# A change to a kernel

A Trainium2 kernel in raw Bass. Each change is traced through the code before it is run; then its result is given, and at the end why.

## The inputs

From the reference program:

~~~python
D_MODEL = 1024
BATCH = 1
SEQ = 1024
DEPTH = 1
MIX_WIDTH = D_MODEL
ATT_WIDTH = MIX_WIDTH // 2
RNN_WIDTH = MIX_WIDTH - ATT_WIDTH
N_ATT_HEADS = 4
ATT_HEAD_DIM = ATT_WIDTH // N_ATT_HEADS
QK_DIM = ATT_HEAD_DIM // 2
N_RNN_BLOCKS = 8
RNN_BLOCK = RNN_WIDTH // N_RNN_BLOCKS
CONV_WIDTH = 4
LRU_C = 8.0
N_GROUPS = 4
EXPERTS_PER_GROUP = 8
N_EXPERTS = N_GROUPS * EXPERTS_PER_GROUP
TOP_K = 2
EXPERT_FF = D_MODEL // 2
Q_BLOCK = 128
MOE_CHUNK = 128
NORM_EPS = 1e-6
HEAD_NORM_EPS = 1e-5
IN_COLS = 3 * ATT_WIDTH + 2 * RNN_WIDTH
kernel_name = 'hymba_diffattn_rglru_hiermoe'
_drawn_inputs = setup_inputs
def setup_inputs(seed: int = 0) -> dict:
    key = jax.random.key(seed)
    ks = jax.random.split(key, 24)
    f32 = jnp.float32
    nrm = lambda k, shape, scale: jax.random.normal(k, shape, f32) * scale
    u = jax.random.uniform(ks[12], (DEPTH, RNN_WIDTH), f32, 0.9, 0.999)
    sa = u ** (1.0 / LRU_C)
    return {
        'x': jax.random.normal(ks[0], (BATCH, SEQ, D_MODEL), f32),
        'mix_norm_w': 1.0 + nrm(ks[1], (DEPTH, D_MODEL), 0.02),
        'w_in': nrm(ks[2], (DEPTH, D_MODEL, IN_COLS), D_MODEL ** -0.5),
        'lambda_q1': nrm(ks[3], (DEPTH, QK_DIM), 0.1),
        'lambda_k1': nrm(ks[4], (DEPTH, QK_DIM), 0.1),
        'lambda_q2': nrm(ks[5], (DEPTH, QK_DIM), 0.1),
        'lambda_k2': nrm(ks[6], (DEPTH, QK_DIM), 0.1),
        'head_norm_w': 1.0 + nrm(ks[7], (DEPTH, ATT_HEAD_DIM), 0.02),
        'conv_w': nrm(ks[8], (DEPTH, CONV_WIDTH, RNN_WIDTH), CONV_WIDTH ** -0.5),
        'conv_b': nrm(ks[9], (DEPTH, RNN_WIDTH), 0.01),
        'w_rgate': nrm(ks[10], (DEPTH, N_RNN_BLOCKS, RNN_BLOCK, RNN_BLOCK), RNN_BLOCK ** -0.5),
        'b_rgate': nrm(ks[11], (DEPTH, RNN_WIDTH), 0.01),
        'w_igate': nrm(ks[13], (DEPTH, N_RNN_BLOCKS, RNN_BLOCK, RNN_BLOCK), RNN_BLOCK ** -0.5),
        'b_igate': nrm(ks[14], (DEPTH, RNN_WIDTH), 0.01),
        'lru_lambda': jnp.log(sa) - jnp.log1p(-sa),
        'w_out': nrm(ks[15], (DEPTH, MIX_WIDTH, D_MODEL), MIX_WIDTH ** -0.5),
        'ffn_norm_w': 1.0 + nrm(ks[16], (DEPTH, D_MODEL), 0.02),
        'w_router_group': nrm(ks[17], (DEPTH, D_MODEL, N_GROUPS), D_MODEL ** -0.5),
        'b_router_group': nrm(ks[18], (DEPTH, N_GROUPS), 0.01),
        'w_router_expert': nrm(ks[19], (DEPTH, D_MODEL, N_EXPERTS), D_MODEL ** -0.5),
        'b_router_expert': nrm(ks[20], (DEPTH, N_EXPERTS), 0.01),
        'w_exp_gate': nrm(ks[21], (DEPTH, N_EXPERTS, D_MODEL, EXPERT_FF), D_MODEL ** -0.5),
        'w_exp_up': nrm(ks[22], (DEPTH, N_EXPERTS, D_MODEL, EXPERT_FF), D_MODEL ** -0.5),
        'w_exp_down': nrm(ks[23], (DEPTH, N_EXPERTS, EXPERT_FF, D_MODEL), EXPERT_FF ** -0.5),
        'final_norm_w': 1.0 + nrm(jax.random.fold_in(key, 99), (D_MODEL,), 0.02),
    }
def setup_inputs(seed=0):
    import zlib
    import numpy as np
    out = dict(_drawn_inputs(seed))
    spreads = {}
    factors = {'lambda_q2': 35.024,
     'b_rgate': 35.199,
     'b_igate': 33.283,
     'b_router_group': 3.235,
     'b_router_expert': 4.45,
     'final_norm_w': 8.156}
    for name, (base, spread) in spreads.items():
        noise = np.random.default_rng([zlib.crc32(name.encode()), seed]).standard_normal(out[name].shape)
        drawn = base * np.exp(spread * noise) if base else spread * noise
        out[name] = __import__('jax').numpy.asarray(drawn.astype(out[name].dtype))
    for name, factor in factors.items():
        out[name] = (out[name] * factor).astype(out[name].dtype)
    return out
~~~

## The kernel

This version passes the check below. Parts that the changes do not touch are left out, as marked.

~~~python
from contextlib import ExitStack
import concourse.bass as bass
from concourse import mybir
P = 128
F32 = mybir.dt.float32
F32R = mybir.dt.float32r
I32 = mybir.dt.int32
U32 = mybir.dt.uint32
ALU = mybir.AluOpType
ACT = mybir.ActivationFunctionType
AX = mybir.AxisListType
SEQ = 1024
D = 1024
KT = D // P
TT = SEQ // P
# ... lines 16 to 18 left out
QK = 64
# ... lines 20 to 33 left out
        self.eng, self.sem, self.n, self.i, self.per, self.mark = eng, sem, 0, None, 0, 0
# ... lines 35 to 57 left out
def project_and_recur(nc, io, persist):
    mixT, qkvT, ident = persist["mixT"], persist["qkvT"], persist["ident"]
    with ExitStack() as ctx:
        sb = lambda name, shape, dt=F32: ctx.enter_context(nc.sbuf_tensor(name, shape, dt))
        sem = lambda name: ctx.enter_context(nc.semaphore(name))
# ... lines 63 to 74 left out
        stat = sb("stat", [P, 3, TT])
# ... lines 76 to 78 left out
        junk, xn_sb, norm_w = tmp[0:2], tmp[2:4], tmp[4]
# ... lines 80 to 82 left out
        norm_w_in = sem("norm_w_in")
# ... lines 84 to 92 left out
        root_ready = sem("root_ready")
# ... lines 94 to 116 left out
        def _(sp):
            for c in range(2):
                sp.dma_start(x_sb(c), io["x"][0][c * P:(c + 1) * P, :]).then_inc(x_in[c], 16)
            sp.dma_start(norm_w[:, :], io["mix_norm_w"][0].partition_broadcast(P)).then_inc(norm_w_in, 16)
# ... lines 121 to 141 left out
        def _(pool):
# ... lines 143 to 148 left out
            for g, src in enumerate((io["w_rgate"], io["w_igate"])):
# ... lines 150 to 158 left out
        def _(act):
            link = Link(act, act_own)
            act.wait_ge(ident0, 3)
            def square(i, c):
                act.wait_ge(x_in[c], i * 16 + 16)
                link(act.activation(junk[c][:, :], x_sb(i * 2 + c), ACT.Square,
                                    accum_out=stat[:, 0, span(i * 2 + c, 1)]))
                act.activation(stat[:, 1, span(i * 2 + c, 1)], stat[:, 0, span(i * 2 + c, 1)], ACT.Sqrt,
                               bias=eps[:, 0:1], scale=1.0 / D).then_inc(root_ready, 1)
            def high(i, c):
                act.wait_ge(turned, i * 2 + (c + 3))
                act.activation(hT_hi[:, :, span(i * 2 * P + c * P, P)],
                               ps_t[c][:, :, :].rearrange("p a (k n) -> p (a k) n", n=P), ACT.Copy).then_inc(hi_out, 1)
            def split_high(n, c):
# ... lines 173 to 175 left out
                act.activation(w_hi[:, c % 2], w_raw[:, c // 2, :, (c % 2) * P:(c % 2 + 1) * P],
                               ACT.Copy).then_inc(w_hi_ready, 1)
            def evacuate(n, dst, c):
                act.wait_ge(proj_done, n + 3)
                act.activation(dst, ps[c % 2][:, :, :].rearrange("p a n -> p (a n)"), ACT.Copy).then_inc(proj_out, 1)
            def gates(i, c):
# ... lines 182 to 188 left out
                act.activation(t_sb[:, :], r_sb[:, :], ACT.Tanh, scale=soft[:, 6, bass.ds(t, 1)]).then_inc(tanh_ready, 1)
                act.activation(a_sb[:, :], r_sb[:, :], ACT.Exp, scale=soft[:, 7, bass.ds(t, 1)]).then_inc(tanh_ready, 1)
# ... lines 191 to 193 left out
            square(0, 0)
            square(0, 1)
            with act.Fori(0, TT // 2 - 1) as i:
                link.loop(i, 2)
                for c in range(2):
                    high(i, c)
                    square(i + 1, c)
# ... lines 201 to 205 left out
            act.activation(soft[:, 2, :], soft[:, 1, :], ACT.Exp, scale=-1.0).then_inc(exp_ready, 1)
# ... lines 207 to 224 left out
            for c in range(4):
                if c < 3:
                    split_high((17 + c, 16 * 5), c + 1)
                if c == 3:
                    act.wait_ge(lru_done, CT + 1)
                    act.activation(q_parts[:, 0], qkvT[:, 0], ACT.Copy).then_inc(hi_out, 1)
                    act.activation(k_parts[:, 0], qkvT[:, 4], ACT.Copy).then_inc(hi_out, 1)
                evacuate(16 + c, qkvT[:, 8 + c], c)
        @block.vector
        def _(dve):
            link = Link(dve, dve_own)
            dve.sem_inc(w_free, 2)
            dve.sem_inc(lru_done, 1)
            def scale(i, c):
                dve.wait_ge(root_ready, i * 2 + (c + 1))
                link(dve.reciprocal(stat[:, 2, span(i * 2 + c, 1)], stat[:, 1, span(i * 2 + c, 1)]))
                dve.wait_ge(turned, i * 2 + (c + 1))
                dve.scalar_tensor_tensor(out=xn_sb[c][:, :], in0=x_sb(i * 2 + c),
                                         scalar=stat[:, 2, span(i * 2 + c, 1)],
                                         in1=norm_w[:, :], op0=ALU.mult, op1=ALU.mult).then_inc(xn_ready, 1)
# ... lines 245 to 249 left out
            dve.wait_ge(norm_w_in, 16)
            scale(0, 0)
            scale(0, 1)
            with dve.Fori(0, TT // 2 - 1) as i:
                link.loop(i, 2)
                for c in range(2):
                    scale(i + 1, c)
                    low(i, c)
            link.end(TT // 2 - 1)
            def split_low(n, c):
# ... lines 260 to 263 left out
                if c % 2 == 1:
                    dve.wait_ge(w_lo_ready, n)
                    dve.sem_inc(w_free, 1)
            def convolve(t):
                x_t = mixT[:, bass.ds(t + 4, 1)].rearrange("p o n -> p (o n)")
                link(dve.tensor_scalar(conv_x[:, :], x_t, chan[:, bass.ds(t + 12, 1)], chan[:, bass.ds(t + 16, 1)],
                                       ALU.mult, ALU.add))
                for back in (1, 2, 3):
                    link(dve.scalar_tensor_tensor(
                        out=conv_x[:, back:], in0=mixT[:, bass.ds(t + 4, 1), 0:SEQ - back].rearrange("p o n -> p (o n)"),
                        scalar=chan[:, bass.ds(t + 4 * (3 - back), 1)],
                        in1=conv_x[:, back:], op0=ALU.mult, op1=ALU.add))
                dve.sem_inc(conv_ready, 1)
            def recur(t):
                dve.wait_ge(tanh_ready, t * 2 + 2)
                link(dve.tensor_tensor(r_sb[:, :], a_sb[:, :], a_sb[:, :], ALU.mult))
                dve.scalar_tensor_tensor(out=t_sb[:, :], in0=r_sb[:, :], scalar=1.0, in1=t_sb[:, :],
                                         op0=ALU.add, op1=ALU.mult).then_inc(ratio_ready, 1)
# ... lines 282 to 284 left out
                link(dve.tensor_tensor_scan(r_sb[:, :], a_sb[:, :], i_sb[:, :], 0.0, ALU.mult, ALU.add))
# ... lines 286 to 299 left out
            link(dve.tensor_scalar(soft[:, 3, :], soft[:, 2, :], 2.0, None, ALU.add))
            link(dve.reciprocal(soft[:, 3, :], soft[:, 3, :]))
# ... lines 302 to 304 left out
            for odd in range(17, 2, -2):
                link(dve.scalar_tensor_tensor(out=soft[:, 5, :], in0=soft[:, 5, :], scalar=1.0 / odd,
                                              in1=soft[:, 4, :], op0=ALU.add, op1=ALU.mult))
            link(dve.scalar_tensor_tensor(out=soft[:, 5, :], in0=soft[:, 5, :], scalar=1.0, in1=soft[:, 3, :],
                                          op0=ALU.add, op1=ALU.mult))
            link(dve.scalar_tensor_tensor(out=soft[:, 5, :], in0=soft[:, 5, :], scalar=2.0, in1=soft[:, 0, :],
                                          op0=ALU.mult, op1=ALU.add))
# ... lines 312 to 330 left out
            for n, parts in enumerate((q_parts, k_parts)):
# ... lines 332 to 334 left out
        def _(pe):
            for free, n in ((turned, 2), (lo_out, 2), (proj_done, 2), (proj_out, 2), (gates_done, 1), (gates_read, 1)):
                pe.sem_inc(free, n)
# ... lines 338 to 380 left out
def attend(nc, io, persist):
    mixT, qkvT, ident, head_ss = (persist[n] for n in ("mixT", "qkvT", "ident", "head_ss"))
    with ExitStack() as ctx:
        sb = lambda name, shape, dt=F32: ctx.enter_context(nc.sbuf_tensor(name, shape, dt))
        sem = lambda name: ctx.enter_context(nc.semaphore(name))
# ... lines 386 to 389 left out
        v_nat = sb("v_nat", [P, HEADS, TT, DH])
        bias8 = sb("bias8", [P, SEQ])
        prob = sb("prob", [P, 4, 2, SEQ])
        attT = sb("attT", [P, 2, SEQ])
        junk = sb("junk", [P, 2, DH])
        lam_in = sb("lam_in", [P, 4, QK])
        lam = sb("lam", [P, 8])
        row_max = sb("row_max", [P, TT, 2])
        neg_max = sb("neg_max", [P, TT, 2])
        row_sum = sb("row_sum", [P, TT, 2])
        inv_sum = sb("inv_sum", [P, TT, 2])
        coef = sb("coef", [P, TT])
        ps_s = [ctx.enter_context(nc.psum_tensor(f"ps_s{c}", [P, SEQ], F32)) for c in range(2)]
        ps_t = ctx.enter_context(nc.psum_tensor("ps_t", [P, SEQ], F32))
        ps_o = [ctx.enter_context(nc.psum_tensor(f"ps_o{n}", [P, HALF], F32)) for n in range(2)]
        lam_loaded = sem("lam_loaded")
        lam_sums = sem("lam_sums")
        lam_exp = sem("lam_exp")
        pool_own = sem("pool_own")
        bias_ready = sem("bias_ready")
        v_ready = sem("v_ready")
        qk_high = sem("qk_high")
        qk_split = sem("qk_split")
        qk_in = [sem(f"qk_in{n}") for n in range(3)]
        scores_done = sem("scores_done")
        scores_read = sem("scores_read")
        max_ready = sem("max_ready")
        exp_done = sem("exp_done")
        att_ready = sem("att_ready")
        turned = sem("turned")
        turned_out = sem("turned_out")
        pv_done = sem("pv_done")
        out_scaled = sem("out_scaled")
        out_squared = sem("out_squared")
        dve_own = sem("dve_own2")
        dve_seen = sem("dve_seen")
        block = ctx.enter_context(nc.Block("attend"))
        loads = [(0, TT // 2, slice(HALF, SEQ), True, True), (1, TT - 1, slice(P, HALF), False, True),
                 (1, TT, slice(0, P), False, True), (2, TT, slice(0, HALF), True, False)]
        dmas = [8, 8, 4]
        width = [(TT - s) * P for s in range(TT)]
        tile_of = [TT - 1 - s for s in range(TT)]
        def pipeline(eng, emit, link=None, per=0):
            for s in range(TT):
                emit(0, s)
            with eng.Fori(1, HEADS - 1) as h:
                if link:
                    link.loop(h - 1, per)
                for s in range(TT):
                    emit(h, s)
            if link:
                link.end(HEADS - 2)
            for s in range(TT):
                emit(HEADS - 1, s)
            for s in range(4):
                emit(HEADS, s)
        def behind(h, s, k):
            head, e = (h, s - k) if s >= k else (h - 1, s - k + TT)
            return None if isinstance(h, int) and not 0 <= head < HEADS else (h * TT + (s - k), head, e)
        def last(h):
            return isinstance(h, int) and h >= HEADS - 1
        def turn_number(h, s):
            return h * (TT + 1) + (s - 1 if s == 0 or isinstance(h, int) and h == HEADS else s)
        def v_number(h):
            return 1 if isinstance(h, int) and h == 0 else h * (TT + 1)
        def tile(tensor, n):
# ... lines 456 to 463 stand in the diff
                    for row in range(2):
                        dst = slice(QK * row, QK * row + QK)
                        if want_k:
                            sp.dma_start(kk[dst, :, c, cols].bitcast(F32), k_parts[src, :, cols].bitcast(F32)
                                         ).then_inc(qk_in[n], 16)
                        if want_q:
                            sp.dma_start(qq[dst, c, cols].bitcast(F32), q_parts[src, row, cols].bitcast(F32)
# ... lines 471 to 476 stand in the diff
                    sp.wait_ge(scores_done, h * TT + (used - TT))
                    arrange(n, cols, want_q, want_k)
            sp.dma_start(qkvT[:, 0:KT], io["w_out"][0].rearrange("(k p) n -> p k n", p=P)).then_inc(persist["wout_in"], 16)
        @block.gpsimd
        def _(pool):
            pool.iota(bias8[:, :], [[8, SEQ]], base=-8 * (SEQ - P), channel_multiplier=-8,
                      allow_small_or_imprecise_dtypes=True).then_inc(pool_own, 1)
            pool.wait_ge(pool_own, 1)
            pool.affine_select(out=bias8[:, :], in_=bias8[:, :], compare_op=ALU.is_ge, fill=-BIG,
                               base=SEQ - P, pattern=[[-1, SEQ]], channel_multiplier=1).then_inc(pool_own, 1)
            pool.wait_ge(pool_own, 2)
            with pool.Fori(0, HEADS) as h:
                pool.wait_ge(scores_read, h * TT + 1)
                pool.sem_inc(pool_own, 1)
                pool.tensor_scalar(bias8[:, :], bias8[:, :], 2.0 ** (-8.0 / HEADS), 1.0,
                                   ALU.mult, ALU.mult).then_inc(bias_ready, 1)
                pool.tensor_copy(vT[:, :], tile(qkvT, h + 8)).then_inc(v_ready, 1)
        @block.scalar
        def _(act):
            act.wait_ge(lam_sums, 2)
            act.activation(lam[:, 2:4], lam[:, 0:2], ACT.Exp).then_inc(lam_exp, 1)
            def split(h):
                act.wait_ge(qk_in[2], h * (16 * dmas[2]))
                act.activation(q_parts[:, 0], tile(qkvT, h), ACT.Copy).then_inc(qk_high, 1)
                act.activation(k_parts[:, 0], tile(qkvT, h + 4), ACT.Copy).then_inc(qk_high, 1)
            def emit(h, s):
                if s == 1 and not (isinstance(h, int) and h == HEADS):
                    act.wait_ge(turned, v_number(h))
                    act.activation(v_nat[:, span(h, 1)].rearrange("p o k n -> p (o k) n"),
                                   ps_t[:, :].rearrange("p (k n) -> p k n", n=P), ACT.Copy).then_inc(turned_out, 1)
                if at := behind(h, s, 2):
                    n, head, e = at
                    act.wait_ge(turned, turn_number(h, s))
                    act.wait_ge(pv_done, n + 1)
                    act.activation(attT[:, e % 2, 0:width[e]], ps_t[:, 0:width[e]], ACT.Copy).then_inc(turned_out, 1)
                if at := behind(h, s, 0):
                    n, head, e = at
                    act.wait_ge(max_ready, n + 1)
                    for c in range(2):
                        ins = act.activation(prob[:, e % 4, c, 0:width[e]], prob[:, e % 4, c, 0:width[e]], ACT.Exp,
                                             bias=neg_max[:, e, c:c + 1], scale=QK ** -0.5,
                                             accum_out=row_sum[:, e, c:c + 1])
                    ins.then_inc(exp_done, 1)
                if s == 2 and not last(h):
                    split(h + 1)
                if at := behind(h, s, 4):
                    n, head, e = at
                    act.wait_ge(out_scaled, n + 1)
                    act.activation(junk[:, e % 2], ps_o[e % 2][:, 0:DH], ACT.Square, scale=inv_sum[:, e, 0:1],
                                   accum_out=head_ss[:, span(head * TT + tile_of[e], 1)]).then_inc(out_squared, 1)
            act.sem_inc(qk_high, 2)
            pipeline(act, emit)
        @block.vector
# ... lines 530 to 535 stand in the diff
                                         ALU.mult, ALU.add, lam[:, n:n + 1]).then_inc(lam_sums, 1)
            dve.wait_ge(lam_exp, 1)
            link(dve.tensor_tensor(lam[:, 4:5], lam[:, 3:4], lam[:, 2:3], ALU.subtract))
            link(dve.tensor_scalar(lam[:, 5:6], lam[:, 4:5], -LAM_INIT, None, ALU.add))
            def split(h):
                dve.wait_ge(qk_high, h * 2 + 2)
                dve.tensor_tensor(q_parts[:, 1], tile(qkvT, h), q_parts[:, 0].bitcast(F32), ALU.subtract).then_inc(qk_split, 1)
                dve.tensor_tensor(k_parts[:, 1], tile(qkvT, h + 4), k_parts[:, 0].bitcast(F32), ALU.subtract).then_inc(qk_split, 1)
            def emit(h, s):
                if at := behind(h, s, 0):
                    n, head, e = at
                    if s == 0:
                        dve.wait_ge(bias_ready, h + 1)
                    dve.wait_ge(scores_done, n + 1)
                    dve.sem_inc(dve_seen, 1)
                    b = bias8[:, SEQ - width[e]:SEQ]
                    dve.tensor_tensor_reduce(prob[:, e % 4, 0, 0:width[e]], ps_s[0][:, 0:width[e]], b, 1.0, -3e38,
                                             ALU.add, ALU.max, row_max[:, e, 0:1])
                    link(dve.tensor_tensor_reduce(prob[:, e % 4, 1, 0:width[e]], ps_s[1][:, 0:width[e]], b, 1.0,
                                                  -3e38, ALU.add, ALU.max, row_max[:, e, 1:2]))
                    dve.sem_inc(scores_read, 1)
                    dve.tensor_scalar(neg_max[:, e, :], row_max[:, e, :], -(QK ** -0.5), None,
                                      ALU.mult).then_inc(max_ready, 1)
                if at := behind(h, s, 1):
                    n, head, e = at
                    dve.wait_ge(exp_done, n + 1)
                    link(dve.reciprocal(inv_sum[:, e, :], row_sum[:, e, :]))
                    link(dve.scalar_tensor_tensor(out=coef[:, e:e + 1], in0=row_sum[:, e, 0:1], scalar=lam[:, 5:6],
                                                  in1=inv_sum[:, e, 1:2], op0=ALU.mult, op1=ALU.mult))
                    dve.scalar_tensor_tensor(out=prob[:, e % 4, 0, 0:width[e]], in0=prob[:, e % 4, 1, 0:width[e]],
                                             scalar=coef[:, e:e + 1], in1=prob[:, e % 4, 0, 0:width[e]],
                                             op0=ALU.mult, op1=ALU.add).then_inc(att_ready, 1)
                if s == 2 and not last(h):
                    split(h + 1)
                if at := behind(h, s, 4):
                    n, head, e = at
                    dve.wait_ge(pv_done, n + 3)
# ... lines 573 to 579 stand in the diff
            for free, n in ((turned_out, 1), (pv_done, 2), (out_squared, 2)):
                pe.sem_inc(free, n)
            for n in range(1, 3):
                pe.sem_inc(qk_in[n], 16 * dmas[n])
            def scores(h, s):
                if s == 0:
                    for n in range(2):
                        pe.wait_ge(qk_in[n], h * (16 * dmas[n]) + 16 * dmas[n])
                if s == TT // 2:
                    pe.wait_ge(qk_in[2], h * (16 * dmas[2]) + 16 * dmas[2])
                pe.wait_ge(scores_read, h * TT + (s + 1))
                qt = slice(tile_of[s] * P, tile_of[s] * P + P)
                for c in range(2):
                    for part in range(2):
                        for lo in range(0, width[s], HALF):
                            cols = slice(lo, min(lo + HALF, width[s]))
                            mm = pe.matmul(ps_s[c][:, cols], qq[:, c, qt], kk[:, part, c, cols], start=part == 0,
                                           stop=part == 1)
                mm.then_inc(scores_done, 1)
            def emit(h, s):
                if behind(h, s, 0):
                    scores(h, s)
                if s == 1 and not (isinstance(h, int) and h == HEADS):
                    pe.wait_ge(turned_out, v_number(h))
                    pe.wait_ge(v_ready, h + 1)
                    for k in range(TT):
                        mm = pe.transpose(ps_t[:, k * P:(k + 1) * P], vT[:, k * P:(k + 1) * P], ident[:, :])
                    mm.then_inc(turned, 1)
                if at := behind(h, s, 2):
                    n, head, e = at
                    pe.wait_ge(att_ready, n + 1)
                    pe.wait_ge(turned_out, turn_number(h, s))
                    for k in range(TT - e):
                        mm = pe.transpose(ps_t[:, k * P:(k + 1) * P], prob[:, e % 4, 0, k * P:(k + 1) * P], ident[:, :])
                    mm.then_inc(turned, 1)
                if at := behind(h, s, 3):
                    n, head, e = at
                    pe.wait_ge(turned_out, (turn_number(h, s - 1) if s else turn_number(h - 1, TT - 1)) + 1)
                    pe.wait_ge(out_squared, n + 1)
                    for k in range(TT - e):
                        mm = pe.matmul(ps_o[e % 2][:, 0:DH], attT[:, e % 2, k * P:(k + 1) * P],
                                       v_nat[:, span(head, 1), k, :].rearrange("p o n -> p (o n)"),
                                       start=k == 0, stop=k == TT - e - 1)
                    mm.then_inc(pv_done, 1)
            pipeline(pe, emit)
def stage(a, b, k):
    n, half, par = a * 2 + (b - k), a + (b - k) // 2, (b - k) % 2
    return None if isinstance(a, int) and not 0 <= n < TT else (n, half, par)
def tile_steps(eng, emit, link=None, per=0):
    for b in (-1, 0, 1):
        emit(0, b)
    with eng.Fori(0, 2) as i:
        if link:
            link.loop(i, per)
        emit(i, 2)
        emit(i, 3)
    if link:
        link.end(2)
    for b in (6, 7, 8, 9):
        emit(0, b)
def need(eng, sem, value):
    if not isinstance(value, int) or value > 0:
        eng.wait_ge(sem, value)
def mix_out(nc, io, persist):
    mixT, ident, head_ss, logits = (persist[n] for n in ("mixT", "ident", "head_ss", "logits"))
    with ExitStack() as ctx:
        sb = lambda name, shape, dt=F32: ctx.enter_context(nc.sbuf_tensor(name, shape, dt))
        sem = lambda name: ctx.enter_context(nc.semaphore(name))
# ... lines 648 to 655 left out
        x2_sb = sb("x2_sb", [P, 2, D])
        norm_w = sb("ffn_w", [P, D])
# ... lines 658 to 661 left out
        stat = sb("stat3", [P, 3, TT])
# ... lines 663 to 680 left out
        root_ready = sem("root3_ready")
# ... lines 682 to 691 left out
        def _(sp):
            sp.dma_start(head_w[:, :], io["head_norm_w"][0].partition_broadcast(P)).then_inc(small_in, 16)
            sp.dma_start(norm_w[:, :], io["ffn_norm_w"][0].partition_broadcast(P)).then_inc(small_in, 16)
            sp.dma_start(w_rt[:, :, 0:NG], io["w_router_group"][0].rearrange("(k p) n -> p k n", p=P)).then_inc(small_in, 16)
            sp.dma_start(w_rt[:, :, NG:], io["w_router_expert"][0].rearrange("(k p) n -> p k n", p=P)).then_inc(small_in, 16)
            sp.dma_start(b_rt[:, 0:NG], io["b_router_group"][0].partition_broadcast(P)).then_inc(small_in, 16)
            sp.dma_start(b_rt[:, NG:], io["b_router_expert"][0].partition_broadcast(P)).then_inc(small_in, 16)
            def emit(a, b):
                if at := stage(a, b, -1):
                    n, half, par = at
                    need(sp, x2_ready, n - 1)
                    sp.dma_start(x_sb[:, par], io["x"][0][span(n * P, P), :]).then_inc(x_in[par], 16)
                if at := stage(a, b, 1):
                    n, half, par = at
                    sp.wait_ge(x2_ready, n + 1)
                    sp.dma_start(persist["x2_d"][span(n * P, P), :], x2_sb[:, par]).then_inc(x2_out[par], 16)
# ... lines 708 to 719 left out
        def _(act):
            link = Link(act, act_own)
            act.wait_ge(eps_set, 2)
            act.activation(head_r[:, :], head_ss[:, :], ACT.Sqrt, bias=eps[:, 0:1], scale=1.0 / DH).then_inc(head_root, 1)
            def emit(a, b):
                if at := stage(a, b, -1):
                    n, half, par = at
                    need(act, y_done, n - 1)
                    act.wait_ge(c_turned, n + 1)
                    act.activation(c_hi[:, par, 0:4], ps_c[par][:, :].rearrange("p (k n) -> p k n", n=P),
                                   ACT.Copy).then_inc(c_high, 1)
                    act.activation(c_hi[:, par, 4:8], mixT[:, 0:4, span(n * P, P)], ACT.Copy).then_inc(c_high, 1)
                if isinstance(a, int) and b == -1:
                    act.wait_ge(persist["wout_in"], 16)
                    for k in k_order:
                        act.activation(wout_hi[:, k], wout_raw[:, k], ACT.Copy).then_inc(wout_high, 1)
                if at := stage(a, b, 0):
                    n, half, par = at
                    act.wait_ge(x2_ready, n + 1)
                    need(act, hn_out[par], half * 32)
                    need(act, hn_turned, n - 1)
                    link(act.activation(hn_sb[:, par], x2_sb[:, par], ACT.Square, accum_out=stat[:, 0, span(n, 1)]))
                    act.activation(stat[:, 1, span(n, 1)], stat[:, 0, span(n, 1)], ACT.Sqrt, bias=eps[:, 1:2],
                                   scale=1.0 / D).then_inc(root_ready, 1)
                if at := stage(a, b, 1):
# ... lines 745 to 747 left out
                    act.activation(hnT[:, par], ps_h[:, :].rearrange("p (k n) -> p k n", n=P), ACT.Copy).then_inc(hnT_ready, 1)
            tile_steps(act, emit, link, 2)
        @block.vector
        def _(dve):
            link = Link(dve, dve_own)
            dve.sem_inc(logits_ready, 1)
            dve.sem_inc(routed, 1)
# ... lines 755 to 757 left out
            link(dve.reciprocal(head_r[:, :], head_r[:, :]))
            def emit(a, b):
                if at := stage(a, b, -1):
                    n, half, par = at
                    need(dve, c_turned, n - 1)
# ... lines 763 to 773 left out
                if isinstance(a, int) and b == -1:
                    for j, k in enumerate(k_order):
# ... lines 776 to 778 left out
                if at := stage(a, b, 0):
# ... lines 780 to 782 left out
                    need(dve, x2_out[par], half * 16)
                    dve.tensor_tensor(x2_sb[:, par], ps_y[par][:, :], x_sb[:, par], ALU.add).then_inc(x2_ready, 1)
                    dve.wait_ge(root_ready, n + 1)
                    link(dve.reciprocal(stat[:, 2, span(n, 1)], stat[:, 1, span(n, 1)]))
                    dve.scalar_tensor_tensor(out=hn_sb[:, par], in0=x2_sb[:, par], scalar=stat[:, 2, span(n, 1)],
                                             in1=norm_w[:, :], op0=ALU.mult, op1=ALU.mult).then_inc(hn_ready, 1)
                if at := stage(a, b, 2):
                    n, half, par = at
                    dve.wait_ge(routed, n + 2)
                    dve.tensor_tensor(logits[:, span(n, 1)].rearrange("p o n -> p (o n)"), ps_c[par][:, 0:NG + NE],
                                      b_rt[:, :], ALU.add).then_inc(logits_ready, 1)
            tile_steps(dve, emit, link, 2)
        @block.tensor
        def _(pe):
# ... lines 797 to 807 left out
            def emit(a, b):
                own = stage(a, b, 0)
                if own:
                    pe.wait_ge(c_split, own[0] + 1)
                    need(pe, x2_ready, own[0] - 1)
                    mix(own[0], own[2], range(KT // 2))
                if at := stage(a, b, -1):
                    n, half, par = at
                    pe.wait_ge(heads_ready, n + 1)
                    need(pe, c_split, n - 1)
                    need(pe, logits_ready, n - 2)
# ... lines 819 to 821 left out
                if at := stage(a, b, 2):
                    n, half, par = at
                    pe.wait_ge(hnT_ready, n + 1)
                    if isinstance(n, int):
                        need(pe, logits_ready, n)
# ... lines 827 to 831 left out
                if at := stage(a, b, 1):
                    n, half, par = at
                    pe.wait_ge(hn_ready, n + 1)
                    need(pe, hnT_ready, n)
# ... lines 836 to 866 left out
def load_gate_up(sp, io, persist, q, e, par):
    for which, name in enumerate(("w_exp_gate", "w_exp_up")):
# ... lines 869 to 873 left out
def route(nc, io, persist):
    logits, gates, extra = (persist[n] for n in ("logits", "gates", "extra"))
    with ExitStack() as ctx:
        sb = lambda name, shape, dt=F32: ctx.enter_context(nc.sbuf_tensor(name, shape, dt))
        sem = lambda name: ctx.enter_context(nc.semaphore(name))
# ... lines 879 to 897 left out
        before = sb("before", [P, NX, NE])
# ... lines 899 to 952 left out
        def _(dve):
# ... lines 954 to 967 left out
            link(dve.tensor_scalar(gcand[:, :, :], gcand[:, :, :], -1.0, BIG, ALU.add, ALU.mult))
            link(dve.tensor_tensor(masked[:, :, :].rearrange("p t (g e) -> p t g e", g=NG),
                                   le.rearrange("p t (g e) -> p t g e", g=NG),
                                   gcand[:, :, :].unsqueeze(3).to_broadcast([P, TT, NG, EPG]), ALU.add))
            first_max(masked[:, :, :], iota_e[:, :, :], cand[:, :, :], idx[:, :], top[:, 0, :], wide_e, hot[:, 0])
            link(dve.scalar_tensor_tensor(out=masked[:, :, :].rearrange("p t e -> p (t e)"),
                                          in0=hot[:, 0].rearrange("p t e -> p (t e)"), scalar=-BIG,
                                          in1=masked[:, :, :].rearrange("p t e -> p (t e)"), op0=ALU.mult, op1=ALU.add))
            first_max(masked[:, :, :], iota_e[:, :, :], cand[:, :, :], idx[:, :], top[:, 1, :], wide_e, hot[:, 1])
            dve.tensor_tensor(diff[:, 0, :], top[:, 1, :], top[:, 0, :], ALU.subtract).then_inc(exp_asked, 1)
            link(dve.tensor_tensor(both[:, :, :], hot[:, 0], hot[:, 1], ALU.add))
            link(dve.memset(cum[:, 0, :], 0.0))
            for t in range(TT):
                link(dve.tensor_tensor(cum[:, t + 1, :], cum[:, t, :], both[:, t, :], ALU.add))
            dve.sem_inc(counts_asked, 1)
            dve.wait_ge(exp_given, 1)
            link(dve.tensor_reduce(gsum[:, :], gexp[:, :, :], AX.X, ALU.add))
            link(dve.reciprocal(gsum[:, :], gsum[:, :]))
            dve.wait_ge(exp_given, 2)
            link(dve.tensor_scalar(diff[:, 2, :], diff[:, 1, :], 1.0, None, ALU.add))
            link(dve.reciprocal(diff[:, 2, :], diff[:, 2, :]))
# ... lines 989 to 994 left out
            for n in range(2, SEQ // P):
                link(dve.scalar_tensor_tensor(out=more[:, :], in0=count, scalar=float(n * P), in1=more[:, :],
                                              op0=ALU.is_gt, op1=ALU.add))
            link(dve.tensor_tensor_scan(upto[:, :], ones[:, 0:NE], more[:, :], 0.0, ALU.mult, ALU.add))
            link(dve.tensor_tensor(base[:, :], upto[:, :], more[:, :], ALU.subtract))
            link(dve.tensor_scalar(base[:, :], base[:, :], float(P), float((NE - 1) * P), ALU.mult, ALU.add))
# ... lines 1001 to 1003 left out
            link(dve.tensor_tensor(slot_e[:, :, :], slot_e[:, :, :], pos[:, 0:TT, :], ALU.add))
            link(dve.tensor_tensor(slot_e[:, :, :], slot_e[:, :, :], per_tile(iota_s[:, :]), ALU.add))
            for which in range(2):
                link(dve.tensor_tensor(cand[:, :, :], slot_e[:, :, :], hot[:, which], ALU.mult))
                link(dve.tensor_reduce(slot_f[:, which, :], cand[:, :, :], AX.X, ALU.add))
# ... lines 1009 to 1020 left out
            link(dve.tensor_reduce(extra_f[:, 0:NX], before[:, :, :], AX.X, ALU.add))
# ... lines 1022 to 1026 left out
            link(dve.tensor_tensor(found[:, 0, :], found[:, 0, :], ps_e[:, 0:CHUNKS], ALU.add))
            link(dve.tensor_scalar(found[:, 1, :], found[:, 0, :], -1.0, None, ALU.add))
# ... lines 1029 to 1042 left out
def experts(nc, io, persist):
# ... lines 1044 to 1047 left out
    with ExitStack() as ctx:
        sb = lambda name, shape, dt=F32: ctx.enter_context(nc.sbuf_tensor(name, shape, dt))
        sem = lambda name: ctx.enter_context(nc.semaphore(name))
# ... lines 1051 to 1075 left out
        def high(act, q, n, r, u, par):
            if n is not None:
                need(act, q.units_done, n - (RING - 1))
            act.activation(two(w_hi, r), raw_unit(u, par), ACT.Copy).then_inc(q.split_high, 1)
# ... lines 1080 to 1087 left out
        def take_entries(pool, copy, ready, n, par, chunk):
            pool.sem_inc(pool_seen, 1)
            pool.tensor_copy(copy[:, par:par + 1], entries[:, span(chunk, 1)]).then_inc(ready, 1)
            pool.wait_ge(ready, n + 1)
            pool.sem_inc(pool_seen, 1)
# ... lines 1093 to 1107 left out
        def x_high(act, q, n, par):
            act.wait_ge(q.x_turned, n + 1)
            act.activation(x_hi[:, par], turned_rows(ps_t[:, :, :]), ACT.Copy).then_inc(q.x_high, 1)
# ... lines 1111 to 1124 left out
        def h_high(act, q, n):
            act.wait_ge(q.h_turned, n + 1)
            act.activation(h_hi[:, :, :], ps_t[:, 0].rearrange("p (f n) -> p f n", n=P), ACT.Copy).then_inc(q.h_high, 1)
# ... lines 1128 to 1133 left out
        def await_y(sp, q, half, par):
            sp.wait_ge(q.y_out[par], half * 16 + 16)
            sp.sem_inc(q.y_free, 1)
# ... lines 1137 to 1198 left out
        def _(act):
            def emit(s, half, par):
                for u in range(UNITS):
                    if u == 1 and has(s):
                        x_high(act, m, s, par)
                    if u == 1 and has(s, 1):
                        act.wait_ge(m.units_done, unit_number(s - 1, KT))
                        need(act, m.h_ready, s - 1)
# ... lines 1207 to 1232 left out
        def _(dve):
            dve.sem_inc(m.y_free, 2)
# ... lines 1235 to 1249 left out
                        low(dve, m, unit_number(s, u), slot(s, u), u, par if u < KT else 1 - par)
            steps(dve, emit)
            take(NE - 1, 1)
            dve.wait_ge(m.y_free, NE + 2)
            def chunk(j):
                x_low(dve, x, j, 0)
                for u in range(UNITS):
                    if u == KT:
                        hidden(dve, x, j, 0)
                        h_low(dve, x, j)
                    low(dve, x, j * UNITS + u, u % RING, u, 0)
                dve.wait_ge(x.units_done, j * UNITS + UNITS)
                take_y(dve, x, 0)
                dve.wait_ge(x.y_free, j + 1)
            more_chunks(dve, chunk)
        @block.tensor
        def _(pe):
            def turn_next(n, half, par):
                pe.wait_ge(m.x_in[par], half * 16 + 16)
                need(pe, m.x_ready, n)
                need(pe, m.h_split, n - 1)
                turn_x(pe, m, par)
            def emit(s, half, par):
                if isinstance(s, int) and s == 0:
                    turn_next(0, 0, 0)
                for u in range(KT):
                    if u == KT // 2 and has(s, 1):
                        turn_h(pe, m, s - 1)
                    if has(s):
                        if u == 0:
                            pe.wait_ge(m.x_ready, s + 1)
                            need(pe, m.h_ready, s - 1)
                        products(pe, m, unit_number(s, u), slot(s, u), gate_up[par], x_hi[:, par, u], x_lo[:, par, u],
                                 u == 0, u == KT - 1)
                if has(s, -1):
                    turn_next(s + 1, half + par, 1 - par)
                if has(s, 1):
                    pe.wait_ge(m.h_split, s)
                    need(pe, m.y_ready, s - 1)
                    for f in range(FT):
                        products(pe, m, unit_number(s, KT + f), slot(s, KT + f), rows_y, h_hi[:, f], h_lo[:, f],
                                 f == 0, f == FT - 1)
            steps(pe, emit)
            pe.wait_ge(m.y_ready, NE)
            def chunk(j):
                pe.wait_ge(x.x_in[0], j * 16 + 16)
                turn_x(pe, x, 0)
                pe.wait_ge(x.x_ready, j + 1)
                for u in range(KT):
                    products(pe, x, j * UNITS + u, u % RING, gate_up[0], x_hi[:, 0, u], x_lo[:, 0, u], u == 0, u == KT - 1)
                turn_h(pe, x, j)
                pe.wait_ge(x.h_split, j + 1)
                for f in range(FT):
                    products(pe, x, j * UNITS + KT + f, (KT + f) % RING, rows_y, h_hi[:, f], h_lo[:, f], f == 0, f == FT - 1)
                pe.wait_ge(x.y_ready, j + 1)
            more_chunks(pe, chunk)
def combine(nc, io, persist, out):
    gates, x2_in, x2_sb = persist["gates"], persist["x2_in"], x2_all(persist)
    with ExitStack() as ctx:
        sb = lambda name, shape, dt=F32: ctx.enter_context(nc.sbuf_tensor(name, shape, dt))
        sem = lambda name: ctx.enter_context(nc.semaphore(name))
        y_sb = sb("y_6", [P, 2, TT, D])
        o_sb = sb("o_6", [P, 2, D])
        norm_w = sb("final_w", [P, D])
        stat = sb("stat6", [P, 3, TT])
        eps = sb("eps6", [P, 1])
        norm_w_in = sem("final_w_in")
# ... lines 1317 to 1322 stand in the diff
        act_own = sem("act_own6")
        dve_own = sem("dve_own6")
        block = ctx.enter_context(nc.Block("combine"))
        @block.sync
        def _(sp):
            for t in range(TT):
                for which in range(2):
                    row = which * SEQ + t * P
                    sp.dma_start(y_sb[:, which, t], persist["y_d"][row:row + P, :]).then_inc(y_in[t], 16)
                if t == 0:
                    sp.dma_start(norm_w[:, :], io["final_norm_w"].partition_broadcast(P)).then_inc(norm_w_in, 16)
            for t in range(TT):
                sp.wait_ge(o_ready, t + 1)
                sp.dma_start(out[0][t * P:(t + 1) * P, :], o_sb[:, t % 2]).then_inc(o_out[t % 2], 16)
            for par in range(2):
                sp.wait_ge(o_out[par], 16 * (TT // 2))
# ... lines 1339 to 1375 stand in the diff
            "ident": ctx.enter_context(nc.sbuf_tensor("ident", [P, P], F32)),
        }
        persist["head_ss"] = ctx.enter_context(nc.sbuf_tensor("head_ss", [P, HEADS * TT], F32))
        persist["logits"] = ctx.enter_context(nc.sbuf_tensor("logits", [P, TT, NG + NE], F32))
        persist["gates"] = ctx.enter_context(nc.sbuf_tensor("gates", [P, 2, TT], F32))
        persist["extra"] = ctx.enter_context(nc.sbuf_tensor("extra", [P, NX + 1], I32))
        persist["x2_d"] = nc.dram_tensor("x2_d", (SEQ, D), F32).ap()
        persist["hn_d"] = nc.dram_tensor("hn_d", (2, SEQ, D), F32).ap()
        persist["y_d"] = nc.dram_tensor("y_d", (2 * SEQ, D), F32).ap()
        persist["entries"] = ctx.enter_context(nc.sbuf_tensor("entries", [P, CHUNKS], I32))
        with nc.sbuf_tensor("mixT", [P, 2 * CT, SEQ], F32) as mixT:
            persist["mixT"] = mixT
            with nc.sbuf_tensor("qkvT", [P, 12, SEQ], F32) as qkvT:
                persist["qkvT"] = qkvT
                persist["wout_in"] = ctx.enter_context(nc.semaphore("wout_in"))
                with nc.sbuf_tensor("q_parts", [P, 2, SEQ], F32R) as q_parts, \
                        nc.sbuf_tensor("k_parts", [P, 2, SEQ], F32R) as k_parts:
                    persist["q_parts"], persist["k_parts"] = q_parts, k_parts
                    project_and_recur(nc, io, persist)
                    attend(nc, io, persist)
                mix_out(nc, io, persist)
        persist["x2_in"] = ctx.enter_context(nc.semaphore("x2_in"))
        with ExitStack() as moe:
            persist["gu_raw"] = moe.enter_context(nc.sbuf_tensor("gu_raw", [P, 2, 2, KT, FF], F32))
            persist["d_raw"] = moe.enter_context(nc.sbuf_tensor("d_raw", [P, 2, FT, D], F32))
            persist["main_sems"] = StepSems(lambda name: moe.enter_context(nc.semaphore(name)), "main", 2)
            route(nc, io, persist)
            experts(nc, io, persist)
            combine(nc, io, persist, out)
_INS = ["x", "mix_norm_w", "w_in", "lambda_q1", "lambda_k1", "lambda_q2", "lambda_k2", "head_norm_w", "conv_w",
        "conv_b", "w_rgate", "b_rgate", "w_igate", "b_igate", "lru_lambda", "w_out", "ffn_norm_w",
        "w_router_group", "b_router_group", "w_router_expert", "b_router_expert", "w_exp_gate", "w_exp_up",
        "w_exp_down", "final_norm_w"]
def kernel(**inputs):
    import numpy as _np
    import concourse.bacc as _bacc
    from concourse.bass_utils import run_bass_kernel_spmd as _run
    nc = _bacc.Bacc("TRN2", target_bir_lowering=False, num_devices=1)
    arrays, io = {}, {}
    for name in _INS:
        a = _np.ascontiguousarray(inputs[name])
        arrays[f"in_{name}"] = a
        io[name] = nc.dram_tensor(f"in_{name}", a.shape, mybir.dt.from_np(a.dtype), kind="ExternalInput").ap()
    out = nc.dram_tensor("out_0", (1, SEQ, D), F32, kind="ExternalOutput").ap()
    build(nc, io, out)
    r = _run(nc, [arrays], core_ids=[0])
    return r.results[0]["out_0"]
~~~

## The check

Each version is built for the chip and then run in the instruction-level simulator with its race detector on. The run must end, and the outputs must be finite and agree with the reference within bounds. A version can fail by a data race, a semaphore race, a deadlock, NaN or inf, wrong values, a read of memory that it has not written, or a refusal by the build. The simulator fills memory that was never written with NaN and refuses most reads of bytes that still belong to an earlier tile. The race detector takes semaphore waits and drains, with what follows from them, as order. Queue order serves between TensorE's matmuls and transposes, except in the row-tile case below; on another engine it does not order a compute instruction's write after an earlier compute instruction's read, whatever the distance. It also counts as data races, when nothing orders them, two engines on one PSUM bank and 32-partition quadrant, reads included; two matmuls from different row tiles of one tiling mode into one bank and quadrant; and two Pool instructions in which different Q7 cores both read or both write the same 16 partitions, the cores being counted from each operand's start partition. A wait on an engine's compute instruction covers its earlier compute instructions. Most reads of SBUF or PSUM bytes last written under another tensor's name are refused, padding included.

## Change 1, to the kernel above

~~~diff
--- before.py
+++ after.py
@@ -456,8 +456,6 @@
             return tensor[:, span(n, 1)].rearrange("p o n -> p (o n)")
         @block.sync
         def _(sp):
-            for n, name in enumerate(("lambda_q1", "lambda_k1", "lambda_q2", "lambda_k2")):
-                sp.dma_start(lam_in[:, n, :], io[name][0].partition_broadcast(P)).then_inc(lam_loaded, 16)
             def arrange(n, cols, want_q, want_k):
                 for c in range(2):
                     src = slice(QK * c, QK * c + QK)
@@ -471,6 +469,8 @@
                                          ).then_inc(qk_in[n], 16)
             sp.wait_ge(qk_split, 2)
             arrange(0, slice(0, SEQ), True, True)
+            for n, name in enumerate(("lambda_q1", "lambda_k1", "lambda_q2", "lambda_k2")):
+                sp.dma_start(lam_in[:, n, :], io[name][0].partition_broadcast(P)).then_inc(lam_loaded, 16)
             with sp.Fori(1, HEADS) as h:
                 sp.wait_ge(qk_split, h * 2 + 2)
                 for n, used, cols, want_q, want_k in loads:
@@ -530,6 +530,7 @@
         def _(dve):
             link = Link(dve, dve_own)
             dve.sem_inc(scores_read, 1)
+            dve.sem_inc(qk_split, 2)
             dve.wait_ge(lam_loaded, 64)
             for n in range(2):
                 dve.tensor_tensor_reduce(lam_in[:, 2 * n, :], lam_in[:, 2 * n, :], lam_in[:, 2 * n + 1, :], 1.0, 0.0,
@@ -573,7 +574,6 @@
                     o = mixT[:, span(head + 4, 1), tile_of[e] * P:tile_of[e] * P + P]
                     dve.tensor_scalar(o.rearrange("p o n -> p (o n)"), ps_o[e % 2][:, 0:DH], inv_sum[:, e, 0:1], None,
                                       ALU.mult).then_inc(out_scaled, 1)
-            dve.sem_inc(qk_split, 2)
             pipeline(dve, emit, link, per=3 * TT)
         @block.tensor
         def _(pe):
@@ -1317,6 +1317,8 @@
         y_in = [sem(f"y_in{t}") for t in range(TT)]
         o_out = [sem(f"o_out{n}") for n in range(2)]
         eps_set = sem("eps_set6")
+        scaled = sem("scaled")
+        normed = sem("normed")
         sum_ready = sem("sum_ready")
         root_ready = sem("root6_ready")
         o_ready = sem("o_ready")
@@ -1339,37 +1341,42 @@
         @block.gpsimd
         def _(pool):
             pool.memset(eps[:, :], NORM_EPS).then_inc(eps_set, 1)
+            pool.wait_ge(norm_w_in, 16)
+            for t in range(TT):
+                pool.wait_ge(normed, t + 1)
+                need(pool, o_out[t % 2], 16 * (t // 2))
+                pool.tensor_tensor(o_sb[:, t % 2], x2_sb[:, t], norm_w[:, :], ALU.mult).then_inc(o_ready, 1)
         @block.vector
         def _(dve):
             link = Link(dve, dve_own)
-            def add(t):
+            def root(t):
+                dve.wait_ge(root_ready, t + 1)
+                dve.reciprocal(stat[:, 2, t:t + 1], stat[:, 1, t:t + 1]).then_inc(scaled, 1)
+            for t in range(TT):
                 dve.wait_ge(x2_in, 16)
                 dve.wait_ge(y_in[t], 32)
                 link(dve.scalar_tensor_tensor(out=x2_sb[:, t], in0=y_sb[:, 0, t], scalar=gates[:, 0, t:t + 1],
                                               in1=x2_sb[:, t], op0=ALU.mult, op1=ALU.add))
                 dve.scalar_tensor_tensor(out=x2_sb[:, t], in0=y_sb[:, 1, t], scalar=gates[:, 1, t:t + 1],
                                          in1=x2_sb[:, t], op0=ALU.mult, op1=ALU.add).then_inc(sum_ready, 1)
-            def norm(t):
-                dve.wait_ge(root_ready, t + 1)
-                link(dve.reciprocal(stat[:, 2, t:t + 1], stat[:, 1, t:t + 1]))
-                need(dve, o_out[t % 2], 16 * (t // 2))
-                dve.scalar_tensor_tensor(out=o_sb[:, t % 2], in0=x2_sb[:, t], scalar=stat[:, 2, t:t + 1],
-                                         in1=norm_w[:, :], op0=ALU.mult, op1=ALU.mult).then_inc(o_ready, 1)
-            dve.wait_ge(norm_w_in, 16)
-            add(0)
-            for t in range(TT):
-                if t + 1 < TT:
-                    add(t + 1)
-                norm(t)
+                if t:
+                    root(t - 1)
+            root(TT - 1)
         @block.scalar
         def _(act):
             link = Link(act, act_own)
             act.wait_ge(eps_set, 1)
-            for t in range(TT):
+            def square(t):
                 act.wait_ge(sum_ready, t + 1)
                 link(act.activation(y_sb[:, 0, t], x2_sb[:, t], ACT.Square, accum_out=stat[:, 0, t:t + 1]))
                 act.activation(stat[:, 1, t:t + 1], stat[:, 0, t:t + 1], ACT.Sqrt, bias=eps[:, 0:1],
                                scale=1.0 / D).then_inc(root_ready, 1)
+            square(0)
+            for t in range(TT):
+                if t + 1 < TT:
+                    square(t + 1)
+                act.wait_ge(scaled, t + 1)
+                act.activation(x2_sb[:, t], x2_sb[:, t], ACT.Copy, scale=stat[:, 2, t:t + 1]).then_inc(normed, 1)
 def build(nc, io, out):
     with ExitStack() as ctx:
         persist = {
~~~

### Trace

1. The hunks in diff order.
 - Hunks 1 and 2 (attend, SP) move the four `lam_in` loads, which increment `lam_loaded`, from the head of the SP stream to after `arrange(0, ...)`.
 - Hunks 3 and 4 (attend, DVE) move `dve.sem_inc(qk_split, 2)` from before `pipeline` to before `dve.wait_ge(lam_loaded, 64)`.
 - Hunk 5 (combine) adds semaphores `scaled` and `normed`.
 - Hunk 6 splits the final norm. DVE keeps the adds and the reciprocal, ACT scales `x2_sb[:, t]` in place, and Pool multiplies by `norm_w` into `o_sb`. The `norm_w_in` and `o_out` waits move to Pool.

2. Does the new SP order make a cycle?
 - SP first runs `sp.wait_ge(qk_split, 2)`, then 8 DMAs (2 c, 2 rows, k and q) that bring `qk_in[0]` to 128, then four loads that bring `lam_loaded` to 64.
 - DVE runs `sem_inc(scores_read, 1)`, `sem_inc(qk_split, 2)`, then the wait for 64.
 - With the increment left in its old place, DVE would wait for loads that SP issues only after the increment. The moved line breaks that cycle.
 - ACT waits `lam_sums` 2, which DVE gives after the loads, and DVE then waits `lam_exp` 1, which ACT gives. The four loads need nothing from PE or ACT. The chain ends.

3. Can a different increment meet a `qk_split` wait? SP waits for 2, then h*2+2: 4 at h=1, 6 at h=2, 8 at h=3. DVE gives 2 at the start, then 2 in each of split(1), split(2) and split(3), for a total of 8. The first 2 precede split(1) in DVE's own stream, and split(1) comes only after the `lam_loaded` wait, which itself follows SP's wait for 2. So each threshold keeps its own increments.

4. The earlier increment releases SP before DVE has waited on anything in this block. Are `q_parts` and `k_parts` of head 0 finished?
 - They are written in the first phase: part 0 of both by ACT (`act.activation(q_parts[:, 0], qkvT[:, 0], ACT.Copy)`), and the split remainder by DVE's loop over `(q_parts, k_parts)`.
 - Previously DVE had waited `lam_exp` and its own links before the increment, and those waits cover earlier ACT and DVE instructions. That cover is gone, and a bare sequencer increment does not signal completion of engine work.
 - What remains is the end of the first `nc.Block`. Its closing code is not printed.
 - Printed lines depend on that end for order. Pool's `iota` writes `bias8` with no wait, in space released by phase one. The old SP stream wrote `lam_in` with no wait.
 - The phase boundary therefore has to order all engines' work, and `q_parts` with it. This is an inference from these unguarded accesses. It is the point in attend that carries most risk.

5. Is `lam_in` read before it lands? DVE waits for 64, and exactly four DMAs of 16 feed that semaphore. By the Trainium skill's DMA page, the data has landed only at the full count, and 64 is the full count of all four together. No other transfer increments `lam_loaded`, so the move affects time only.

6. Combine, DVE stream: add(0); add(1), root(0); add(2), root(1); and so on to add(7), root(6); then root(7).
 - ACT stream: square(0); square(1), wait `scaled` 1, copy(0); square(2), wait `scaled` 2, copy(1); and so on to square(7), copy(6); then copy(7).
 - First trip: root(0) waits `root_ready` 1, which square(0) gives after `sum_ready` 1. ACT's square(1) needs `sum_ready` 2, and add(1) precedes root(0) on DVE. ACT then gets `scaled` 1.
 - Middle trip, t=3: ACT's square(4) needs add(4), which DVE issues after root(2). root(2) needs `root_ready` 3 from square(2), issued long before.
 - Last trip: root(7) needs `root_ready` 8 from square(7), which precedes copy(6) on ACT. Then copy(7) needs `scaled` 8.
 - No add waits on Pool or on a copy, so no circle forms.

7. ACT overwrites `x2_sb[:, t]` after its own Square read it. Is that write after read ordered, given that queue order does not serve on ACT?
 - Square(t) is wrapped in `link`, and Sqrt(t), later on ACT, increments `root_ready`.
 - DVE's `dve.wait_ge(root_ready, t + 1)` followed by the reciprocal with `.then_inc(scaled, 1)` returns to ACT as `act.wait_ge(scaled, t + 1)`. A wait on Sqrt(t) covers the earlier Square(t).
 - DVE's writes of `x2_sb[:, t]` are covered by `sum_ready`, and the first of the two is linked before the second reads it.
 - The `x2_sb[:, t + 1]` slice that square(t+1) reads is a different slice from the one copy(t) writes.

8. Who writes `stat[:, 2, t]` before the copy reads it? The reciprocal does, and `scaled` rides on it, so the semaphore marks completion. Each t has its own column, and no column is written again. `stat[:, 1, t]` is read by the reciprocal after `root_ready`.

9. Is the ACT operand legal? It is a Copy with a `[P, 1]` fp32 SBUF scale. The ScalarE page gives `func(scale * in + bias)` with scale as an immediate or a per-partition pointer operand, for whichever table is read. Other calls in the kernel pass pointer scales to Square, Tanh and Exp. Copy is listed as having its own operand handling in the compiler, which leaves a small doubt; nothing printed bars a pointer scale.

10. Pool's multiply has three SBUF operands of shape [128, 1024] fp32, all starting at partition 0 like the DVE call it replaces, provided that `x2_all` (not printed) gives whole-partition SBUF, as DVE's use of `x2_sb[:, t]` beside `y_sb` shows. No PSUM is involved. With all operands starting at partition 0, each Q7 core works on its own 16 partitions, so cores do not cross.

11. Pool counts.
 - `norm_w_in` reaches 16 from its one DMA, whose only reader is now Pool, and Pool waits for it.
 - At t=0 and 1 `need` emits nothing. At t=2 it waits `o_out[0]` 16, and at t=7 `o_out[1]` 48.
 - SP issues the store of t after `o_ready` t+1, so a later store on the same parity cannot fill the count early: Pool has not yet produced its tile.
 - `normed` t+1 covers copy(t). SP's closing wait of 64 per parity matches four stores.
 - DVE's removed `norm_w_in` and `o_out` waits guarded only `norm_w` and `o_sb`, which DVE no longer touches.

12. Values: the old product was x2 * inv * w in one instruction. The new one rounds the same fp32 product in two places. Square's scratch still goes to `y_sb[:, 0, t]`, not into `x2_sb`, and Square(t) reads the row before copy(t) scales it, so the sum of squares uses the unscaled row.

13. Names: `scaled` and `normed` are new in the printed text. Unseen semaphore lists could hold the same string, but nothing printed does.

14. Weighing: no fault follows from the printed lines. The riskiest new access is ACT's in-place write of `x2_sb[:, t]`, closed by `act.wait_ge(scaled, t + 1)`. Behind it stands SP's earlier read of `q_parts`, which rests on the end of the previous block; if that failed, a data race would be met first. The forecast is a pass.

Verdict before the run: it passes the check (chance of passing: 86 in 100).

### Result

The version passed the check.

## Why change 1 passed

A near version deadlocked:

~~~text
DeadlockException: Deadlock detected!
simulate(): machine quiescent with 12 timeline(s) still parked — deadlock:
  Core 0: DVE waits for SP, SP waits for DVE.
  The program has branches, so an instruction said to be still to come may never run.
  Core 0: DVE is stuck at I-2062 (CustomDveAnt, kernel.py:535): lam_loaded (Sem135) is 0 and must be >= 64. SP I-1656 (DMACopy, kernel.py:473) would add 16, but comes 8 instructions after I-1648, where SP is stuck; 3 more instructions would add to it.
[cut]
~~~

From that version to this one:

~~~diff
--- before.py
+++ after.py
@@ -531,4 +531,5 @@
             link = Link(dve, dve_own)
             dve.sem_inc(scores_read, 1)
+            dve.sem_inc(qk_split, 2)
             dve.wait_ge(lam_loaded, 64)
             for n in range(2):
@@ -574,5 +575,4 @@
                     dve.tensor_scalar(o.rearrange("p o n -> p (o n)"), ps_o[e % 2][:, 0:DH], inv_sum[:, e, 0:1], None,
                                       ALU.mult).then_inc(out_scaled, 1)
-            dve.sem_inc(qk_split, 2)
             pipeline(dve, emit, link, per=3 * TT)
         @block.tensor
~~~

The place most likely to break was the start of `attend`. The change moves the four `lam_in` loads behind `sp.wait_ge(qk_split, 2)` and `arrange(0, slice(0, SEQ), True, True)`, while DVE stops early at `dve.wait_ge(lam_loaded, 64)`. The line that keeps it right is `dve.sem_inc(qk_split, 2)`, now placed before that wait: SP gets its 2, issues the arrangement and then the four loads, 4 × 16 = 64, and DVE goes on.

The near version left the increment just before `pipeline(dve, emit, link, per=3 * TT)`, after the `lam_loaded` wait. Its message shows the cycle: DVE is stuck with `lam_loaded` at 0, and the SP DMA that would add 16, I-1656, comes 8 instructions after I-1648, where SP is stuck. Eight is the number of DMAs that `arrange(0, ...)` issues, which puts I-1648 at the first of them, the instruction that the `qk_split` wait holds back. The message prints "SP waits for DVE" but the cut text does not name that semaphore.

The rule comes from the code: an increment must not stand behind a wait that depends on it. In `combine`, ACT's in-place scaling is ordered by `act.wait_ge(scaled, t + 1)`.

The trace in hindsight. Step 2 decided it: it named the exact cycle of the near version and the moved line that breaks it. Its counts hold: 8 arrangement DMAs, 64 on `lam_loaded`; step 3's total of 8 on `qk_split` and step 11's final 64 per parity are also right. 

Step 4 rested on the unprinted end of the first block; the pass settles, for the simulator, that SP's earlier read of `q_parts` is ordered. Step 9's doubt about a pointer scale on Copy and step 13's about unseen semaphore names are settled for build and simulator too. Step 10 took `x2_all` on DVE's use. What the chip does is not run.

To carry over. When DMA loads are moved behind a semaphore wait on their issuing queue, check that the engine which gives that semaphore does not first wait for those same loads.
